# A change to a kernel

A Trainium2 kernel in raw Bass for eight cores. Each change is traced through the code before it is run; then its result is given, and at the end why.

## The inputs

From the reference program:

~~~python
D_MODEL = 2048
BATCH = 1
SEQ = 16384
DEPTH = 1
DEC_BATCH = 16
DEC_SEQ = 64
D_A = D_MODEL // 2
D_B = D_MODEL - D_A
CONV_A_W = 3
CONV_B_W = 31
D_IN = 3 * D_A + 2 * D_B
D_FF = 5632
EPS = 1e-6
def setup_inputs(seed: int = 0) -> dict:
    key = jax.random.key(seed)
    ks = jax.random.split(key, 20)
    f32 = jnp.float32
    nrm = lambda k, shape, scale: jax.random.normal(k, shape, f32) * scale
    gain = lambda k, shape: 1.0 + 0.01 * jax.random.normal(k, shape, f32)
    return {
        "x_prompt": nrm(ks[0], (BATCH, SEQ, D_MODEL), 1.0),
        "x_sample": nrm(ks[1], (DEC_BATCH, DEC_SEQ, D_MODEL), 1.0),
        "state_conv_a": nrm(ks[2], (DEPTH, DEC_BATCH, CONV_A_W - 1, D_A), 1.0),
        "state_conv_b": nrm(ks[3], (DEPTH, DEC_BATCH, CONV_B_W - 1, D_B), 1.0),
        "ffn1_norm": gain(ks[4], (DEPTH, D_MODEL)),
        "ffn1_w_gate": nrm(ks[5], (DEPTH, D_MODEL, D_FF), D_MODEL ** -0.5),
        "ffn1_w_up": nrm(ks[6], (DEPTH, D_MODEL, D_FF), D_MODEL ** -0.5),
        "ffn1_w_down": nrm(ks[7], (DEPTH, D_FF, D_MODEL), D_FF ** -0.5),
        "mix_norm": gain(ks[8], (DEPTH, D_MODEL)),
        "w_in": nrm(ks[9], (DEPTH, D_MODEL, D_IN), D_MODEL ** -0.5),
        "conv_a_w": nrm(ks[10], (DEPTH, CONV_A_W, D_A), CONV_A_W ** -0.5),
        "conv_b_w": nrm(ks[11], (DEPTH, CONV_B_W, D_B), CONV_B_W ** -0.5),
        "conv_b_bias": nrm(ks[12], (DEPTH, D_B), 0.01),
        "conv_b_ln_g": gain(ks[13], (DEPTH, D_B)),
        "conv_b_ln_b": nrm(ks[14], (DEPTH, D_B), 0.01),
        "w_out": nrm(ks[15], (DEPTH, D_A + D_B, D_MODEL), (D_A + D_B) ** -0.5),
        "ffn2_norm": gain(ks[16], (DEPTH, D_MODEL)),
        "ffn2_w_gate": nrm(ks[17], (DEPTH, D_MODEL, D_FF), D_MODEL ** -0.5),
        "ffn2_w_up": nrm(ks[18], (DEPTH, D_MODEL, D_FF), D_MODEL ** -0.5),
        "ffn2_w_down": nrm(ks[19], (DEPTH, D_FF, D_MODEL), D_FF ** -0.5),
        "final_norm": gain(jax.random.fold_in(key, 99), (D_MODEL,)),
    }
~~~

## The kernel

This version passes the check below. Parts that the changes do not touch are left out, as marked.

~~~python
import contextlib
import numpy as np
import concourse.bass as bass
import concourse.mybir as mybir
from concourse.bass_utils import run_bass_kernel_spmd
F32 = mybir.dt.float32
BF16 = mybir.dt.bfloat16
AF = mybir.ActivationFunctionType
ALU = mybir.AluOpType
P = 128
NCORES = 8
NPASS = 3
HALO = 32
SMP = 64
SA = 2
SB = 30
WA = 3
WB = 31
EPS = 1e-6
NW1 = 6
NW2 = 5
NBANK = 8
NEXT = 4
class Sig:
    def __init__(self, step=1):
        self.step, self.n, self.value, self.handle = step, 0, {}, None
    def up(self, *key):
        self.n += self.step
        assert self.value.setdefault(key, self.n) == self.n, key
        return self.handle, self.step
    def at(self, *key):
        return self.handle, self.value.get(key, 1) if self.handle is None else self.value[key]
    def end(self):
        return self.handle, max(self.value.values(), default=1)
class Blank:
    def op(self, *a, **k):
        return self
    wait_ge = then_inc = matmul = transpose = activation = tensor_tensor = tensor_scalar = op
    scalar_tensor_tensor = tensor_copy = memset = reciprocal = dma_start = op
def build_program(D, FF, G, T):
    KC = D // P
    FC = FF // P
    NG = FC // G
    DA = D // 2
    CA = DA // P
    NCW = WA + WB + 3
    HN = T // 2
    NWIN = 5 * CA
# ... lines 49 to 61 left out
    ob_d = dt("ob", [CA, 3, P, SB], F32, kind="ExternalOutput").ap()
    x1_d = dt("x1", [NPASS, P, KC, T], F32, kind="Internal").ap()
    ym_d = dt("ym", [NPASS, P, KC, T], BF16, kind="Internal").ap()
    EXB = 3 * SB + T
    EXA = 3 * SA + T
    es = contextlib.ExitStack()
    sb = lambda name, shape, d: es.enter_context(nc.sbuf_tensor(name, shape, d))
    x = sb("x", [P, KC, T], F32)
    h = sb("h", [P, KC, T], BF16)
    ym = sb("ymix", [P, KC, T], BF16)
    actb = sb("actb", [P, G, T], BF16)
    w1 = sb("w1", [P, NW1, KC * P], BF16)
    w2 = sb("w2", [P, NW2, G * P], BF16)
    cvo = sb("cvo", [P, CA, T], F32)
    ext = sb("ext", [P, NEXT * EXB], F32)
    exa = sb("exa", [P, EXA], F32)
    tmp = sb("tmp", [P, 4, HN], F32)
    sqt = sb("sqt", [P, 2, HN], F32)
    acc = sb("acc", [P, T], F32)
    rstd = sb("rstd", [P, T], F32)
    yst = sb("yst", [P, 2, T], BF16)
    nw = sb("nws", [P, 4, KC], F32)
    cw = sb("cws", [P, CA, NCW], F32)
    ones = sb("ones", [P, P], F32)
    stb = sb("stb", [P, CA, SB], F32)
    sta = sb("sta", [P, CA, SA], F32)
    sinb = sb("sinb", [P, CA, 2, SB], F32)
    sina = sb("sina", [P, CA, 2, SA], F32)
    osta = sb("osta", [P, CA, 3, SA], F32)
    bank = [es.enter_context(nc.psum_tensor(f"bank{i}", [P, 512], F32)) for i in range(NBANK)]
    lsum, lsq, lt0, lt1 = (ext[:, i * T:(i + 1) * T] for i in range(4))
    mm, act, dve = Sig(), Sig(), Sig()
    w1_in = [Sig(16) for _ in range(NW1)]
    w2_in = [Sig(16) for _ in range(NW2)]
    cst = Sig(16)
    x_in = [Sig(16) for _ in range(KC)]
    x_out = [Sig(16) for _ in range(KC)]
    ym_in = [Sig(16) for _ in range(4)]
    ym_out = [Sig(16) for _ in range(2)]
    ob_out = [Sig(16) for _ in range(NEXT)]
    oa_out = Sig(16)
    sigs = {"mm": mm, "act": act, "dve": dve, "cst": cst, "oa_out": oa_out}
    for name, many in (("w1_in", w1_in), ("w2_in", w2_in), ("x_in", x_in), ("x_out", x_out), ("ym_in", ym_in),
                       ("ym_out", ym_out), ("ob_out", ob_out)):
        for i, s in enumerate(many):
            sigs[f"{name}{i}"] = s
    bank_of = {}
# ... lines 109 to 111 left out
    def half2(p):
        ln = (T - own2[p]) // 2
        return [(own2[p], ln), (own2[p] + ln, ln)]
# ... lines 115 to 120 left out
    def cols(nid, n):
        return half1[n] if nid[0] in ("n1", "n2") else half2(nid[1])[n]
    def norm_before(nid):
        i = norms.index(nid)
        return norms[i - 1] if i else None
    def sq_no(nid, d, n):
        k = [(dd, nn) for dd, nn in sq_order(nid) if dd > 0].index((d, n))
        return norms.index(nid) * 2 * (KC - 1) + k
    def sq_order(nid):
        if nid[0] == "n1":
            return [(d, n) for d in range(KC) for n in range(2)]
        if nid[0] == "n3":
            return tail_order(KC, 4)
        return tail_order(KC, NW2)
    def tail_order(count, tail):
        out = [(d, n) for d in range(count - tail) for n in range(2)]
        return out + [(d, n) for n in range(2) for d in range(count - tail, count)]
    def lead_order(j0, count, lead):
        out = [(j, n) for n in range(2) for j in range(j0, j0 + lead)]
        return out + [(j, n) for j in range(j0 + lead, j0 + count) for n in range(2)]
    def ffn_order(g):
        return lead_order(g * G, G, 2 if g == 0 else 0)
    def down_order(g):
        return tail_order(KC, NW2 if g == NG - 1 else 0)
    def segments(p, S):
        if p < NPASS - 1:
            segs = [(0, T, "zero" if p == 0 else "carry")]
        else:
            segs = [(0, T - 2 * SMP, "carry"), (T - 2 * SMP, SMP, "in0"), (T - SMP, SMP, "in1")]
        out, eo = [], 0
        for s0, ln, kd in segs:
            out.append((s0, ln, kd, eo))
            eo += S + ln
        return out
    def pieces(n, segs):
        n0, nl = half1[n]
        res = []
        for sg in segs:
            a, b = max(n0, sg[0]), min(n0 + nl, sg[0] + sg[1])
            if a < b:
                res.append((a - n0, b - a, a, sg))
        return res
    def own_steps(p):
        return {1: 24, 2: 24, 3: 24, 4: 18, 5: 18, 6: 24}
    TAPS_M = sum(own_steps(0).values())
    TAPS = CA * WB
    J_TAP = 2
    TAP_J = 8
    J_LN = J_TAP + (TAPS - TAPS_M + TAP_J - 1) // TAP_J
    def prog_pe(e):
        user = [None] * NBANK
        count = {"group": 0, "w1": 0, "w2": 0}
        def take(key, freed_by, freed_at):
            i = count["group"] % NBANK
            count["group"] += 1
            if user[i]:
                e.wait_ge(*user[i][0].at(*user[i][1]))
            user[i] = (freed_by, freed_at)
            bank_of[key] = i
            return bank[i]
        def group(key, ps, n0, nl, lhs, rhs, nk, stepwise=None):
            for k in range(nk):
                if stepwise is not None:
                    e.wait_ge(*stepwise(k))
                t = e.matmul(ps[:, 0:nl], lhsT=lhs(k), rhs=rhs[:, k, n0:n0 + nl], start=(k == 0), stop=(k == nk - 1))
            t.then_inc(*mm.up(*key))
        def w1_tile(i, first):
            if first:
                e.wait_ge(*w1_in[i % NW1].at(i))
            return lambda k: w1[:, i % NW1, k * P:(k + 1) * P]
        def w2_tile(i, first):
            if first:
                e.wait_ge(*w2_in[i % NW2].at(i))
            return lambda k: w2[:, i % NW2, k * P:(k + 1) * P]
        def norm_sum(nid, n):
            n0, nl = cols(nid, n)
            ps = take(("ones", nid, n), act, ("sd", nid, n))
            e.wait_ge(*dve.at("acc", nid, KC - 1, n))
            e.matmul(ps[:, 0:nl], lhsT=ones[:], rhs=acc[:, n0:n0 + nl], start=True, stop=True).then_inc(*mm.up("ones", nid, n))
        def ln_sum(q, n):
            n0, nl = half1[n]
            for name, src in (("lsum", lsum), ("lsq", lsq)):
                ps = take((name, q, n), dve, ("lmean", q, n) if name == "lsum" else ("lvar", q, n))
                e.wait_ge(*dve.at(name, q, CA - 1))
                e.matmul(ps[:, 0:nl], lhsT=ones[:], rhs=src[:, n0:n0 + nl], start=True, stop=True).then_inc(*mm.up(name, q, n))
        def ffn(p, f, q, nid_end):
            halves = half1 if f == 0 else half2(p)
            nid = ("n1", p) if f == 0 else ("n3", p)
            w0 = count["w1"]
            for g in range(NG):
                for j, n in ffn_order(g):
                    n0, nl = halves[n]
                    for s, name, freed in ((0, "gate", act), (1, "up", dve)):
                        i = w0 + 2 * j + s
                        ps = take((name, p, f, j, n), freed, ("silu" if s == 0 else "act", p, f, j, n))
                        lhs = w1_tile(i, n == 0)
                        step = (lambda k: dve.at("h", nid, k, n)) if j == 0 and s == 0 else None
                        group((name, p, f, j, n), ps, n0, nl, lhs, h, KC, step)
                        w1_last[i] = (name, p, f, j, n)
                        if f == 1 and j == 0 and n == 0 and s == 0:
                            norm_sum(("n3", p), 1)
                    if q is not None and n == 1 and j == J_LN + 5:
                        ln_sum(q, 0)
                        ln_sum(q, 1)
                v0 = count["w2"]
                for i, (d, n) in enumerate(down_order(g)):
                    n0, nl = halves[n]
                    ps = take(("down", p, f, g, d, n), dve, ("down", p, f, g, d, n))
# ... lines 229 to 278 left out
    def act_square(e, nid, d, n):
# ... lines 280 to 284 left out
        else:
            e.wait_ge(*dve.at("down", nid[1], 0 if nid[0] == "n2" else 1, NG - 1, d, n))
        if d == 0:
            if norm_before(nid):
                e.wait_ge(*mm.at("ones", norm_before(nid), 1))
            dst = acc[:, n0:n0 + nl]
        else:
# ... lines 292 to 294 left out
            dst = sqt[:, k % 2, 0:nl]
        e.activation(out=dst, in_=x[:, d, n0:n0 + nl], func=AF.Square).then_inc(*act.up("sq", nid, d, n))
    def act_root(e, nid, n):
        n0, nl = cols(nid, n)
        prev = norm_before(nid)
        if prev:
            e.wait_ge(*dve.at("y" if prev[0] == "nf" else "h", prev, KC - 1, 1))
        e.wait_ge(*mm.at("ones", nid, n))
        e.activation(out=rstd[:, n0:n0 + nl], in_=bank[bank_of[("ones", nid, n)]][:, 0:nl], func=AF.Sqrt,
                     scale=1.0 / D, bias=EPS).then_inc(*act.up("sd", nid, n))
    def act_ffn(e, p, f, q, nid_end):
        halves = half1 if f == 0 else half2(p)
        k, before = 0, []
        for g in range(NG):
            for j, n in ffn_order(g):
                n0, nl = halves[n]
                e.wait_ge(*mm.at("gate", p, f, j, n))
                if k >= 2:
                    e.wait_ge(*dve.at("act", p, f, *before[k - 2]))
                elif f == 0 and p > 0 or f == 1 and p == 0:
                    e.wait_ge(*dve.at("glu", p - 1 if f == 0 else NPASS - 1, CA - 1, 1))
                elif f == 1:
                    e.wait_ge(*dve.at("act", p - 1, 1, FC - 1, 1))
                before.append((j, n))
                e.activation(out=tmp[:, k % 2, 0:nl], in_=bank[bank_of[("gate", p, f, j, n)]][:, 0:nl],
                             func=AF.Silu).then_inc(*act.up("silu", p, f, j, n))
                k += 1
                if q is not None:
                    act_ln(e, q, j, n)
            if g == NG - 1:
                for i, (d, n) in enumerate(down_order(g)):
                    act_square(e, nid_end, d, n)
                    if i == 2 * (KC - NW2) + NW2 + 1:
                        act_root(e, nid_end, 0)
    def act_ln(e, q, j, n):
        c = 2 * (j - J_LN) + n
        if 0 <= c < CA:
            e.wait_ge(*dve.at("tap", q, CA - 1, WB - 1, 1))
            if c == 0 and q == NPASS - 1:
                for s in range(NEXT):
                    e.wait_ge(*ob_out[s].end())
            if c >= 3:
                e.wait_ge(*dve.at("lsq", q, c - 2))
            e.activation(out=(lsq if c == 0 else lt0 if c % 2 else lt1), in_=cvo[:, c, :],
                         func=AF.Square).then_inc(*act.up("lsqr", q, c))
        if j == J_LN + 7:
            n0, nl = half1[n]
            e.wait_ge(*dve.at("lvar", q, n))
            e.activation(out=lt0[:, n0:n0 + nl], in_=lt1[:, n0:n0 + nl], func=AF.Sqrt,
                         bias=EPS).then_inc(*act.up("lsd", q, n))
        c = j - (J_LN + 9)
        if 0 <= c < CA and n == 1:
            e.wait_ge(*dve.at("lcv", q, c))
            e.wait_ge(*(ym_out[c % 2].at(q, c - 2, 1) if c >= 2 else ym_out[c % 2].at(q, CA - 2 + c, 0)))
            e.activation(out=yst[:, c % 2, :], in_=cvo[:, c, :], func=AF.Silu, scale=cw[:, c, WA + WB + 1:WA + WB + 2],
                         bias=cw[:, c, WA + WB + 2:WA + WB + 3]).then_inc(*act.up("yb", q, c))
    def act_mixer(e, p):
        act_root(e, ("n2", p), 1)
        for c in range(CA):
            for n, (n0, nl) in enumerate(half1):
                e.wait_ge(*mm.at("g", p, c, n))
                e.wait_ge(*(dve.at("glu", p, c - 1, n) if c else dve.at("act", p, 0, FC - 1, 1)))
                e.activation(out=tmp[:, n, 0:nl], in_=bank[bank_of[("g", p, c, n)]][:, 0:nl],
                             func=AF.Sigmoid).then_inc(*act.up("sig", p, c, n))
                e.wait_ge(*mm.at("C", p, c, n))
                if c or p:
                    e.wait_ge(*dve.at("ya", p if c else p - 1, c - 1 if c else CA - 1, n))
                e.activation(out=tmp[:, 2 + n, 0:nl], in_=bank[bank_of[("C", p, c, n)]][:, 0:nl],
                             func=AF.Identity).then_inc(*act.up("cc", p, c, n))
            if p + 1 < NPASS and c in (4, 5):
                for d in range((c - 4) * KC // 2, (c - 3) * KC // 2):
                    for n in range(2):
                        act_square(e, ("n1", p + 1), d, n)
            if p + 1 < NPASS and c == 6:
                act_root(e, ("n1", p + 1), 0)
                act_root(e, ("n1", p + 1), 1)
# ... lines 371 to 386 left out
    def dve_add(e, nid, d, n):
        n0, nl = cols(nid, n)
        e.wait_ge(*act.at("sq", nid, d, n))
        if d > 0:
            k = sq_no(nid, d, n)
            if d > 1:
                e.wait_ge(*dve.at("acc", nid, d - 1, n))
            e.tensor_tensor(out=acc[:, n0:n0 + nl], in0=acc[:, n0:n0 + nl], in1=sqt[:, k % 2, 0:nl],
                            op=ALU.add).then_inc(*dve.up("acc", nid, d, n))
            dve.value[("sqadd", k)] = dve.value[("acc", nid, d, n)]
    def dve_rstd(e, nid, n):
        n0, nl = cols(nid, n)
        e.wait_ge(*act.at("sd", nid, n))
        e.reciprocal(out=rstd[:, n0:n0 + nl], in_=rstd[:, n0:n0 + nl]).then_inc(*dve.up("rstd", nid, n))
        e.wait_ge(*dve.at("rstd", nid, n))
    def dve_h(e, nid, d0, d1, n):
        n0, nl = cols(nid, n)
        for d in range(d0, d1):
            if d == 0:
                if nid[0] == "n1" and nid[1] > 0:
                    e.wait_ge(*mm.at("b", nid[1] - 1, CA - 1, n))
                elif nid[0] == "n2":
                    e.wait_ge(*mm.at("up", nid[1], 0, FC - 1, 1))
                elif nid[0] == "n3":
                    e.wait_ge(*(mm.at("up", nid[1] - 1, 1, FC - 1, 1) if nid[1] else mm.at("b", NPASS - 1, CA - 1, 1)))
            g = nw[:, gain[nid[0]], d:d + 1]
            e.scalar_tensor_tensor(out=h[:, d, n0:n0 + nl], in0=x[:, d, n0:n0 + nl], scalar=g, in1=rstd[:, n0:n0 + nl],
                                   op0=ALU.mult, op1=ALU.mult).then_inc(*dve.up("h", nid, d, n))
    def dve_down(e, p, f, g, d, n):
        n0, nl = (half1 if f == 0 else half2(p))[n]
        xs = x[:, d, n0:n0 + nl]
        e.wait_ge(*mm.at("down", p, f, g, d, n))
        if g > 0:
            e.wait_ge(*dve.at("down", p, f, g - 1, d, n))
        e.scalar_tensor_tensor(out=xs, in0=bank[bank_of[("down", p, f, g, d, n)]][:, 0:nl], scalar=0.5, in1=xs,
                               op0=ALU.mult, op1=ALU.add).then_inc(*dve.up("down", p, f, g, d, n))
    def taps(e, q, first, count):
        last = q == NPASS - 1
        for t in range(first, min(first + count, TAPS)):
            c, k = divmod(t, WB)
            b = (c % NEXT) * EXB
            if last:
                ln, e1 = T - 2 * SMP, SB + T - 2 * SMP
                two = [(ext[:, b + k:b + k + ln], cvo[:, c, 0:ln]),
                       (ext[:, b + e1:b + e1 + 2 * (SB + SMP)].rearrange("p (s w) -> p s w", w=SB + SMP)[:, :, k:k + SMP],
                        cvo[:, c, ln:T].rearrange("p (s w) -> p s w", w=SMP))]
            else:
                two = [(ext[:, b + i * HN + k:b + i * HN + k + HN], cvo[:, c, i * HN:(i + 1) * HN]) for i in range(2)]
            for i, (src, dst) in enumerate(two):
                if k == 0:
                    e.wait_ge(*dve.at("past", q, c))
                    e.wait_ge(*dve.at("glu", q, c, 1))
                    if i == 0 and q > 0:
                        e.wait_ge(*act.at("yb", q - 1, c))
                    e.tensor_scalar(out=dst, in0=src, scalar1=cw[:, c, WA:WA + 1], scalar2=cw[:, c, WA + WB:WA + WB + 1],
                                    op0=ALU.mult, op1=ALU.add).then_inc(*dve.up("tap", q, c, k, i))
                else:
                    e.wait_ge(*dve.at("tap", q, c, k - 1, i))
                    e.scalar_tensor_tensor(out=dst, in0=src, scalar=cw[:, c, WA + k:WA + k + 1], in1=dst, op0=ALU.mult,
                                           op1=ALU.add).then_inc(*dve.up("tap", q, c, k, i))
    def dve_ln(e, q, j, n):
        k = j - J_TAP
        if 0 <= k and TAPS_M + k * TAP_J < TAPS:
            taps(e, q, TAPS_M + k * TAP_J + n * (TAP_J // 2), TAP_J // 2)
        if j == J_LN:
            if n == 0 and q == NPASS - 1:
                for s in range(NEXT):
                    e.wait_ge(*ob_out[s].end())
            for c in range(1 + 4 * n, min(5 + 4 * n, CA)):
                e.wait_ge(*dve.at("tap", q, CA - 1, WB - 1, 1))
                if c > 1:
                    e.wait_ge(*dve.at("lsum", q, c - 1))
                e.tensor_tensor(out=lsum, in0=cvo[:, 0, :] if c == 1 else lsum, in1=cvo[:, c, :],
                                op=ALU.add).then_inc(*dve.up("lsum", q, c))
        c = 2 * (j - J_LN) + n - 1
        if 0 < c < CA:
            e.wait_ge(*act.at("lsqr", q, c))
            if c > 1:
                e.wait_ge(*dve.at("lsq", q, c - 1))
            e.tensor_tensor(out=lsq, in0=lsq, in1=(lt0 if c % 2 else lt1), op=ALU.add).then_inc(*dve.up("lsq", q, c))
        if j == J_LN + 6:
            n0, nl = half1[n]
            e.wait_ge(*mm.at("lsum", q, n))
            e.wait_ge(*mm.at("lsum", q, 1))
            e.tensor_scalar(out=lsum[:, n0:n0 + nl], in0=bank[bank_of[("lsum", q, n)]][:, 0:nl], scalar1=1.0 / DA,
                            scalar2=None, op0=ALU.mult).then_inc(*dve.up("lmean", q, n))
            e.wait_ge(*dve.at("lmean", q, n))
            e.tensor_tensor(out=lt0[:, n0:n0 + nl], in0=lsum[:, n0:n0 + nl], in1=lsum[:, n0:n0 + nl],
                            op=ALU.mult).then_inc(*dve.up("lmsq", q, n))
            e.wait_ge(*dve.at("lmsq", q, n))
            e.wait_ge(*mm.at("lsq", q, n))
            e.scalar_tensor_tensor(out=lt1[:, n0:n0 + nl], in0=bank[bank_of[("lsq", q, n)]][:, 0:nl], scalar=1.0 / DA,
                                   in1=lt0[:, n0:n0 + nl], op0=ALU.mult, op1=ALU.subtract).then_inc(*dve.up("lvar", q, n))
        if j == J_LN + 8:
            n0, nl = half1[n]
            e.wait_ge(*act.at("lsd", q, n))
            e.wait_ge(*mm.at("lsq", q, 1))
            e.reciprocal(out=lsq[:, n0:n0 + nl], in_=lt0[:, n0:n0 + nl]).then_inc(*dve.up("lrs", q, n))
        c = j - (J_LN + 9)
        if 0 <= c < CA and n == 0:
            e.wait_ge(*dve.at("lrs", q, 1))
            e.tensor_tensor(out=cvo[:, c, :], in0=cvo[:, c, :], in1=lsum, op=ALU.subtract).then_inc(*dve.up("lc", q, c))
            e.wait_ge(*dve.at("lc", q, c))
            e.tensor_tensor(out=cvo[:, c, :], in0=cvo[:, c, :], in1=lsq, op=ALU.mult).then_inc(*dve.up("lcv", q, c))
    def dve_ffn(e, p, f, q, nid_end):
        halves = half1 if f == 0 else half2(p)
        nid = ("n1", p) if f == 0 else ("n3", p)
        k = 0
        for g in range(NG):
            for j, n in ffn_order(g):
                n0, nl = halves[n]
                if g == 0 and j == 0 and n == 0 and not (nid == ("n1", 0)):
                    if nid[0] == "n3":
                        dve_rstd(e, nid, 1)
                    dve_h(e, nid, 0, KC, 1)
                e.wait_ge(*act.at("silu", p, f, j, n))
                e.wait_ge(*mm.at("up", p, f, j, n))
                e.tensor_tensor(out=actb[:, j - g * G, n0:n0 + nl], in0=tmp[:, k % 2, 0:nl],
                                in1=bank[bank_of[("up", p, f, j, n)]][:, 0:nl], op=ALU.mult).then_inc(*dve.up("act", p, f, j, n))
                k += 1
                if q is not None:
                    dve_ln(e, q, j, n)
            for i, (d, n) in enumerate(down_order(g)):
                dve_down(e, p, f, g, d, n)
                if g < NG - 1:
                    continue
                if i >= 1:
                    dve_add(e, nid_end, *down_order(g)[i - 1])
                r = i - (2 * (KC - NW2) + NW2)
                if r == 2:
                    dve_rstd(e, nid_end, 0)
                if r >= 2:
                    dve_out(e, nid_end, 5 * (r - 2), min(KC, 5 * (r - 1)) if r < NW2 - 1 else KC, 0)
            if g == NG - 1:
                dve_add(e, nid_end, *down_order(g)[-1])
    def dve_out(e, nid, d0, d1, n):
        if nid[0] != "nf":
            return dve_h(e, nid, d0, d1, n)
        n0, nl = cols(nid, n)
        for d in range(d0, d1):
            e.wait_ge(*act.at("sq", nid, d, n))
            e.scalar_tensor_tensor(out=x[:, d, n0:n0 + nl], in0=x[:, d, n0:n0 + nl], scalar=nw[:, 3, d:d + 1],
                                   in1=rstd[:, n0:n0 + nl], op0=ALU.mult, op1=ALU.mult).then_inc(*dve.up("y", nid, d, n))
    def dve_mixer(e, p):
        segb, sega = segments(p, SB), segments(p, SA)
        done = 0
        for c in range(CA):
            b = (c % NEXT) * EXB
            if p == NPASS - 1 and c >= NEXT:
                e.wait_ge(*ob_out[c % NEXT].at(c - NEXT, 2))
            elif p > 0 and c < NEXT:
                e.wait_ge(*dve.at("lcv", p - 1, CA - 1))
            for i, (s0, ln, kd, eo) in enumerate(segb):
                dst = ext[:, b + eo:b + eo + SB]
                if kd == "zero":
                    t = e.memset(dst, 0.0)
                else:
                    if kd == "carry":
                        e.wait_ge(*dve.at("keep", p - 1, c))
                    t = e.tensor_copy(out=dst, in_=stb[:, c, :] if kd == "carry" else sinb[:, c, int(kd[-1]), :])
            t.then_inc(*dve.up("past", p, c))
# ... lines 548 to 554 left out
            for n in range(2):
                if c == 0 and n == 0:
                    dve_rstd_second(e, p)
                if c == CA - 1 and n == 1 and p + 1 < NPASS:
                    dve_h(e, ("n1", p + 1), 0, KC, 0)
                e.wait_ge(*act.at("sig", p, c, n))
                pcs = pieces(n, segb)
                for i, (bo, ln, tc, sg) in enumerate(pcs):
                    ec = b + sg[3] + SB + (tc - sg[0])
                    t = e.tensor_tensor(out=ext[:, ec:ec + ln], in0=bank[bank_of[("u", p, c, n)]][:, bo:bo + ln],
                                        in1=tmp[:, n, bo:bo + ln], op=ALU.mult)
                t.then_inc(*dve.up("glu", p, c, n))
                e.wait_ge(*act.at("cc", p, c, n))
                e.wait_ge(*mm.at("v", p, c, n))
                pcs = pieces(n, sega)
                for i, (bo, ln, tc, sg) in enumerate(pcs):
                    ec = sg[3] + SA + (tc - sg[0])
                    t = e.tensor_tensor(out=exa[:, ec:ec + ln], in0=bank[bank_of[("v", p, c, n)]][:, bo:bo + ln],
                                        in1=tmp[:, 2 + n, bo:bo + ln], op=ALU.mult)
                t.then_inc(*dve.up("cv", p, c, n))
# ... lines 575 to 589 left out
                if n == 0:
                    if c >= 2:
                        e.wait_ge(*ym_out[c % 2].at(p, c - 2, 0))
                    elif p > 0:
                        e.wait_ge(*ym_out[c % 2].at(p - 1, CA - 2 + c, 1))
                n0, nl = half1[n]
                e.tensor_tensor(out=yst[:, c % 2, n0:n0 + nl], in0=tmp[:, 2 + n, 0:nl],
                                in1=bank[bank_of[("b", p, c, n)]][:, 0:nl], op=ALU.mult).then_inc(*dve.up("ya", p, c, n))
                if c in own_steps(p):
                    m = own_steps(p)[c] // 2
                    taps(e, p, done, m)
                    done += m
            e.wait_ge(*dve.at("glu", p, c, 1))
            if p < NPASS - 1:
                e.tensor_copy(out=stb[:, c, :], in_=ext[:, b + T:b + T + SB])
                e.tensor_copy(out=sta[:, c, :], in_=exa[:, T:T + SA]).then_inc(*dve.up("keep", p, c))
            else:
                for i, (s0, ln, kd, eo) in enumerate(sega):
                    t = e.tensor_copy(out=osta[:, c, i, :], in_=exa[:, eo + ln:eo + ln + SA])
                t.then_inc(*dve.up("keep", p, c))
            if p + 1 < NPASS and c in (4, 5):
                for d in range((c - 4) * KC // 2, (c - 3) * KC // 2):
# ... lines 612 to 616 left out
    def dve_rstd_second(e, p):
        dve_rstd(e, ("n2", p), 1)
        dve_h(e, ("n2", p), 0, KC, 1)
    def prog_dve(e):
        e.memset(ones[:], 1.0).then_inc(*dve.up("ones"))
        e.wait_ge(*cst.end())
        for d, n in sq_order(("n1", 0)):
            dve_add(e, ("n1", 0), d, n)
        for n in range(2):
            dve_rstd(e, ("n1", 0), n)
            dve_h(e, ("n1", 0), 0, KC, n)
        for p in range(NPASS):
            dve_ffn(e, p, 0, p - 1 if p else None, ("n2", p))
            dve_mixer(e, p)
        for p in range(NPASS):
            order = sq_order(("n3", p))
            for i, (d, n) in enumerate(order):
                n0, nl = half2(p)[n]
                e.wait_ge(*mm.at("out", p, d, n))
                if i % 2 == 0 or i >= 2 * (KC - 4):
                    e.wait_ge(*x_in[d].at("x1", p))
                e.tensor_tensor(out=x[:, d, n0:n0 + nl], in0=bank[bank_of[("out", p, d, n)]][:, 0:nl],
                                in1=x[:, d, n0:n0 + nl], op=ALU.add).then_inc(*dve.up("out", p, d, n))
                if i >= 1:
                    dve_add(e, ("n3", p), *order[i - 1])
                r = i - (2 * (KC - 4) + 4)
                if r == 2:
                    dve_rstd(e, ("n3", p), 0)
                if r >= 2:
                    dve_h(e, ("n3", p), 8 * (r - 2), 8 * (r - 1), 0)
            dve_add(e, ("n3", p), *order[-1])
            dve_ffn(e, p, 1, NPASS - 1 if p == 0 else None, ("nf", p))
            dve_rstd(e, ("nf", p), 1)
            dve_out(e, ("nf", p), 0, KC, 1)
    def prog_pool(e):
        count = {"w1": 0, "w2": 0}
        def load1(src):
            i = count["w1"]
            count["w1"] += 1
            if i >= NW1:
                e.wait_ge(*mm.at(*w1_last[i - NW1]))
            e.dma_start(out=w1[:, i % NW1, :], in_=src).then_inc(*w1_in[i % NW1].up(i))
        def load2(src):
            i = count["w2"]
            count["w2"] += 1
            if i >= NW2:
                e.wait_ge(*mm.at(*w2_last[i - NW2]))
            e.dma_start(out=w2[:, i % NW2, :], in_=src).then_inc(*w2_in[i % NW2].up(i))
        def ffn(f):
            for g in range(NG):
                for j in range(g * G, (g + 1) * G):
                    load1(wgu[f][j, 0])
                    load1(wgu[f][j, 1])
                for d in range(KC):
                    load2(wdn[f][g * KC + d])
        for p in range(NPASS):
            ffn(0)
            for i in range(NWIN):
                load1(win[i])
        for p in range(NPASS):
            for d in range(KC):
                load1(wout[d])
            ffn(1)
    def prog_sp(e):
        e.dma_start(out=nw[:].rearrange("p a k -> p (a k)"), in_=nw_d).then_inc(*cst.up(0))
        e.dma_start(out=cw[:].rearrange("p c k -> p (c k)"), in_=cw_d).then_inc(*cst.up(1))
        e.dma_start(out=sinb[:].rearrange("p c s k -> p (c s k)"), in_=sb_d).then_inc(*cst.up(2))
        e.dma_start(out=sina[:].rearrange("p c s k -> p (c s k)"), in_=sa_d).then_inc(*cst.up(3))
        for d in range(KC):
            e.dma_start(out=x[:, d, :], in_=xin[0, :, d, :]).then_inc(*x_in[d].up("n1", 0))
        for p in range(NPASS):
# ... lines 688 to 692 left out
            for c in range(CA):
                if c < 4:
                    for d in range(4 * c, 4 * c + 4):
                        e.wait_ge(*dve.at("h", ("n2", p), d, 1))
                        e.wait_ge(*x_out[d].at("x1", p))
                        if p + 1 < NPASS:
# ... lines 699 to 703 left out
                if p == NPASS - 1:
                    e.wait_ge(*dve.at("glu", p, c, 1))
                    for i, (s0, ln, kd, eo) in enumerate(segments(p, SB)):
                        a = (c % NEXT) * EXB + eo + ln
                        e.dma_start(out=ob_d[c, i], in_=ext[:, a:a + SB]).then_inc(*ob_out[c % NEXT].up(c, i))
                e.wait_ge(*dve.at("ya", p, c, 1))
                e.dma_start(out=ym_d[p, :, c, :], in_=yst[:, c % 2, :]).then_inc(*ym_out[c % 2].up(p, c, 0))
            if p == NPASS - 1:
                e.wait_ge(*dve.at("keep", p, CA - 1))
                e.dma_start(out=oa_d, in_=osta[:].rearrange("p c s k -> p (c s k)")).then_inc(*oa_out.up(0))
        for p in range(NPASS):
# ... lines 715 to 718 left out
            for d in range(KC):
                e.wait_ge(*dve.at("y", ("nf", p), d, 1))
                a = own2[p]
                e.dma_start(out=y_d[p, :, d, a:T], in_=x[:, d, a:T]).then_inc(*x_out[d].up("y", p))
# ... lines 723 to 725 left out
                    e.dma_start(out=x[:, d, :], in_=x1_d[p + 1, :, d, :]).then_inc(*x_in[d].up("x1", p + 1))
        for d in range(KC):
            e.wait_ge(*x_out[d].end())
        for s in range(NEXT):
            e.wait_ge(*ob_out[s].end())
        e.wait_ge(*oa_out.end())
    def store_yb(e, q):
        for c in range(CA):
            e.wait_ge(*act.at("yb", q, c))
            e.dma_start(out=ym_d[q, :, CA + c, :], in_=yst[:, c % 2, :]).then_inc(*ym_out[c % 2].up(q, c, 1))
    def load_ym(e, p):
        for s in range(2):
            e.wait_ge(*ym_out[s].at(p, CA - 2 + s, 1))
        if p:
            e.wait_ge(*mm.at("out", p - 1, KC - 1, 1))
        for i in range(4):
            e.dma_start(out=ym[:, 4 * i:4 * i + 4, :], in_=ym_d[p, :, 4 * i:4 * i + 4, :]).then_inc(*ym_in[i].up(p))
    for prog in (prog_pe, prog_act, prog_dve, prog_pool, prog_sp):
        prog(Blank())
    for name, s in sigs.items():
        s.n, s.handle = 0, es.enter_context(nc.semaphore(name))
# ... lines 747 to 749 left out
            def _(e):
                prog_pe(e)
            @block.scalar
            def _(e):
                prog_act(e)
            @block.vector
            def _(e):
                prog_dve(e)
            @block.gpsimd
            def _(e):
                prog_pool(e)
            @block.sync
            def _(e):
                prog_sp(e)
    return nc
def prep_inputs(inp, G):
# ... lines 766 to 768 left out
    SEQ, D = xp.shape
    KC = D // P
    DA = D // 2
    CA = DA // P
    FC = inp["ffn1_w_gate"].shape[-1] // P
    NG = FC // G
    PT = SEQ // NCORES
    T = (HALO + PT + 2 * SMP) // NPASS
    assert NPASS * T == HALO + PT + 2 * SMP and xs.shape[0] == 2 * NCORES and xs.shape[1] == SMP
    def tiles(W):
        n = W.shape[1] // P
        return f(W.reshape(KC, P, n, P).transpose(2, 1, 0, 3).reshape(n, P, KC * P))
# ... lines 781 to 811 left out
def assemble(results, dims):
# ... lines 813 to 817 left out
    CA = DA // P
# ... lines 819 to 829 left out
    return (yp, ys, cap, cbp, cas, cbs)
def pick_group(FC):
    for g in (11, 8, 4, 2, 1):
        if FC % g == 0:
            return g
    return 1
def kernel(**inputs):
    D = inputs["x_prompt"].shape[-1]
    FF = inputs["ffn1_w_gate"].shape[-1]
    G = pick_group(FF // P)
    maps, dims = prep_inputs(inputs, G)
    nc = build_program(D, FF, G, dims[-1])
    res = run_bass_kernel_spmd(nc, maps, core_ids=list(range(NCORES)))
    return assemble(res.results, dims)
~~~

## The check

Each version is built for the chip and then run in the instruction-level simulator with its race detector on. The run must end, and the outputs must be finite and agree with the reference within bounds. A version can fail by a data race, a semaphore race, a deadlock, NaN or inf, wrong values, a read of memory that it has not written, or a refusal by the build. The simulator fills memory that was never written with NaN and refuses most reads of bytes that still belong to an earlier tile. The race detector takes semaphore waits and drains, with what follows from them, as order. Queue order serves between TensorE's matmuls and transposes, except in the row-tile case below; on another engine it does not order a compute instruction's write after an earlier compute instruction's read, whatever the distance. It also counts as data races, when nothing orders them, two engines on one PSUM bank and 32-partition quadrant, reads included; two matmuls from different row tiles of one tiling mode into one bank and quadrant; and two Pool instructions in which different Q7 cores both read or both write the same 16 partitions, the cores being counted from each operand's start partition. A wait on an engine's compute instruction covers its earlier compute instructions. Most reads of SBUF or PSUM bytes last written under another tensor's name are refused, padding included.

## Change 1, to the kernel above

~~~diff
--- before.py
+++ after.py
@@ -20,7 +20,6 @@
 NW1 = 6
 NW2 = 5
 NBANK = 8
-NEXT = 4
 class Sig:
     def __init__(self, step=1):
         self.step, self.n, self.value, self.handle = step, 0, {}, None
@@ -72,8 +71,7 @@
     actb = sb("actb", [P, G, T], BF16)
     w1 = sb("w1", [P, NW1, KC * P], BF16)
     w2 = sb("w2", [P, NW2, G * P], BF16)
-    cvo = sb("cvo", [P, CA, T], F32)
-    ext = sb("ext", [P, NEXT * EXB], F32)
+    rows = sb("rows", [P, CA + 3, EXB], F32)
     exa = sb("exa", [P, EXA], F32)
     tmp = sb("tmp", [P, 4, HN], F32)
     sqt = sb("sqt", [P, 2, HN], F32)
@@ -89,7 +87,8 @@
     sina = sb("sina", [P, CA, 2, SA], F32)
     osta = sb("osta", [P, CA, 3, SA], F32)
     bank = [es.enter_context(nc.psum_tensor(f"bank{i}", [P, 512], F32)) for i in range(NBANK)]
-    lsum, lsq, lt0, lt1 = (ext[:, i * T:(i + 1) * T] for i in range(4))
+    cvo = [rows[:, (c - 1) % (CA + 1), 0:T] for c in range(CA)]
+    lsum, lsq, lt0, lt1 = rows[:, CA - 1, 0:T], rows[:, CA + 1, 0:T], rows[:, CA + 2, 0:T], exa[:, 0:T]
     mm, act, dve = Sig(), Sig(), Sig()
     w1_in = [Sig(16) for _ in range(NW1)]
     w2_in = [Sig(16) for _ in range(NW2)]
@@ -98,7 +97,7 @@
     x_out = [Sig(16) for _ in range(KC)]
     ym_in = [Sig(16) for _ in range(4)]
     ym_out = [Sig(16) for _ in range(2)]
-    ob_out = [Sig(16) for _ in range(NEXT)]
+    ob_out = [Sig(16) for _ in range(CA)]
     oa_out = Sig(16)
     sigs = {"mm": mm, "act": act, "dve": dve, "cst": cst, "oa_out": oa_out}
     for name, many in (("w1_in", w1_in), ("w2_in", w2_in), ("x_in", x_in), ("x_out", x_out), ("ym_in", ym_in),
@@ -160,13 +159,26 @@
             if a < b:
                 res.append((a - n0, b - a, a, sg))
         return res
-    def own_steps(p):
-        return {1: 24, 2: 24, 3: 24, 4: 18, 5: 18, 6: 24}
-    TAPS_M = sum(own_steps(0).values())
     TAPS = CA * WB
     J_TAP = 2
-    TAP_J = 8
-    J_LN = J_TAP + (TAPS - TAPS_M + TAP_J - 1) // TAP_J
+    def taps_mixer(q, c, n):
+        if q < NPASS - 1:
+            return {1: (3, 3), 2: (4, 3), 3: (4, 3), 4: (0, 3), 5: (0, 3), 6: (2, 2)}.get(c, (0, 0))
+        return {1: (3, 2), 2: (3, 3), 3: (3, 3), 4: (3, 3), 5: (3, 3), 6: (3, 3)}.get(c, (0, 0))
+    def taps_tile(q, j):
+        return 6 if j >= J_TAP else 0
+    def taps_down(q, g):
+        return 0 if g > 1 else 2 if q < NPASS - 1 else 1
+    def norm_tile(q):
+        t = 2 * sum(sum(taps_mixer(q, c, 0)) for c in range(CA))
+        for j in range(FC):
+            if t >= TAPS:
+                return j
+            t += taps_tile(q, j)
+            if (j + 1) % G == 0:
+                t += KC * taps_down(q, j // G)
+    J_LN = [norm_tile(q) for q in range(NPASS)]
+    assert max(J_LN) + 9 + CA - 1 < FC
     def prog_pe(e):
         user = [None] * NBANK
         count = {"group": 0, "w1": 0, "w2": 0}
@@ -219,7 +231,7 @@
                         w1_last[i] = (name, p, f, j, n)
                         if f == 1 and j == 0 and n == 0 and s == 0:
                             norm_sum(("n3", p), 1)
-                    if q is not None and n == 1 and j == J_LN + 5:
+                    if q is not None and n == 1 and j == J_LN[q] + 5:
                         ln_sum(q, 0)
                         ln_sum(q, 1)
                 v0 = count["w2"]
@@ -327,26 +339,23 @@
                     if i == 2 * (KC - NW2) + NW2 + 1:
                         act_root(e, nid_end, 0)
     def act_ln(e, q, j, n):
-        c = 2 * (j - J_LN) + n
+        c = 2 * (j - J_LN[q]) + n
         if 0 <= c < CA:
-            e.wait_ge(*dve.at("tap", q, CA - 1, WB - 1, 1))
-            if c == 0 and q == NPASS - 1:
-                for s in range(NEXT):
-                    e.wait_ge(*ob_out[s].end())
+            e.wait_ge(*all_taps(q))
             if c >= 3:
                 e.wait_ge(*dve.at("lsq", q, c - 2))
-            e.activation(out=(lsq if c == 0 else lt0 if c % 2 else lt1), in_=cvo[:, c, :],
+            e.activation(out=(lsq if c == 0 else lt0 if c % 2 else lt1), in_=cvo[c],
                          func=AF.Square).then_inc(*act.up("lsqr", q, c))
-        if j == J_LN + 7:
+        if j == J_LN[q] + 7:
             n0, nl = half1[n]
             e.wait_ge(*dve.at("lvar", q, n))
             e.activation(out=lt0[:, n0:n0 + nl], in_=lt1[:, n0:n0 + nl], func=AF.Sqrt,
                          bias=EPS).then_inc(*act.up("lsd", q, n))
-        c = j - (J_LN + 9)
+        c = j - (J_LN[q] + 9)
         if 0 <= c < CA and n == 1:
             e.wait_ge(*dve.at("lcv", q, c))
             e.wait_ge(*(ym_out[c % 2].at(q, c - 2, 1) if c >= 2 else ym_out[c % 2].at(q, CA - 2 + c, 0)))
-            e.activation(out=yst[:, c % 2, :], in_=cvo[:, c, :], func=AF.Silu, scale=cw[:, c, WA + WB + 1:WA + WB + 2],
+            e.activation(out=yst[:, c % 2, :], in_=cvo[c], func=AF.Silu, scale=cw[:, c, WA + WB + 1:WA + WB + 2],
                          bias=cw[:, c, WA + WB + 2:WA + WB + 3]).then_inc(*act.up("yb", q, c))
     def act_mixer(e, p):
         act_root(e, ("n2", p), 1)
@@ -420,51 +429,54 @@
             e.wait_ge(*dve.at("down", p, f, g - 1, d, n))
         e.scalar_tensor_tensor(out=xs, in0=bank[bank_of[("down", p, f, g, d, n)]][:, 0:nl], scalar=0.5, in1=xs,
                                op0=ALU.mult, op1=ALU.add).then_inc(*dve.up("down", p, f, g, d, n))
-    def taps(e, q, first, count):
+    def taps(e, q, done, count):
         last = q == NPASS - 1
-        for t in range(first, min(first + count, TAPS)):
+        for t in range(done["taps"], min(done["taps"] + count, TAPS)):
+            done["taps"] += 1
             c, k = divmod(t, WB)
-            b = (c % NEXT) * EXB
             if last:
                 ln, e1 = T - 2 * SMP, SB + T - 2 * SMP
-                two = [(ext[:, b + k:b + k + ln], cvo[:, c, 0:ln]),
-                       (ext[:, b + e1:b + e1 + 2 * (SB + SMP)].rearrange("p (s w) -> p s w", w=SB + SMP)[:, :, k:k + SMP],
-                        cvo[:, c, ln:T].rearrange("p (s w) -> p s w", w=SMP))]
+                parts = [(rows[:, c, k:k + ln], cvo[c][:, 0:ln]),
+                         (rows[:, c, e1:e1 + 2 * (SB + SMP)].rearrange("p (s w) -> p s w", w=SB + SMP)[:, :, k:k + SMP],
+                          cvo[c][:, ln:T].rearrange("p (s w) -> p s w", w=SMP))]
             else:
-                two = [(ext[:, b + i * HN + k:b + i * HN + k + HN], cvo[:, c, i * HN:(i + 1) * HN]) for i in range(2)]
-            for i, (src, dst) in enumerate(two):
+                parts = [(rows[:, c, k:k + T], cvo[c])]
+            for i, (src, dst) in enumerate(parts):
                 if k == 0:
                     e.wait_ge(*dve.at("past", q, c))
                     e.wait_ge(*dve.at("glu", q, c, 1))
-                    if i == 0 and q > 0:
-                        e.wait_ge(*act.at("yb", q - 1, c))
+                    if i == 0 and c > 0:
+                        e.wait_ge(*dve.at("tap", q, c - 1, WB - 1, len(parts) - 1))
+                        if last:
+                            e.wait_ge(*ob_out[c - 1].end())
+                        else:
+                            e.wait_ge(*dve.at("keep", q, c - 1))
                     e.tensor_scalar(out=dst, in0=src, scalar1=cw[:, c, WA:WA + 1], scalar2=cw[:, c, WA + WB:WA + WB + 1],
                                     op0=ALU.mult, op1=ALU.add).then_inc(*dve.up("tap", q, c, k, i))
                 else:
                     e.wait_ge(*dve.at("tap", q, c, k - 1, i))
                     e.scalar_tensor_tensor(out=dst, in0=src, scalar=cw[:, c, WA + k:WA + k + 1], in1=dst, op0=ALU.mult,
                                            op1=ALU.add).then_inc(*dve.up("tap", q, c, k, i))
-    def dve_ln(e, q, j, n):
-        k = j - J_TAP
-        if 0 <= k and TAPS_M + k * TAP_J < TAPS:
-            taps(e, q, TAPS_M + k * TAP_J + n * (TAP_J // 2), TAP_J // 2)
-        if j == J_LN:
+    def all_taps(q):
+        return dve.at("tap", q, CA - 1, WB - 1, 1 if q == NPASS - 1 else 0)
+    def dve_ln(e, q, done, j, n):
+        taps(e, q, done, taps_tile(q, j) // 2)
+        if j == J_LN[q]:
             if n == 0 and q == NPASS - 1:
-                for s in range(NEXT):
-                    e.wait_ge(*ob_out[s].end())
+                e.wait_ge(*ob_out[CA - 1].end())
             for c in range(1 + 4 * n, min(5 + 4 * n, CA)):
-                e.wait_ge(*dve.at("tap", q, CA - 1, WB - 1, 1))
+                e.wait_ge(*all_taps(q))
                 if c > 1:
                     e.wait_ge(*dve.at("lsum", q, c - 1))
-                e.tensor_tensor(out=lsum, in0=cvo[:, 0, :] if c == 1 else lsum, in1=cvo[:, c, :],
+                e.tensor_tensor(out=lsum, in0=cvo[0] if c == 1 else lsum, in1=cvo[c],
                                 op=ALU.add).then_inc(*dve.up("lsum", q, c))
-        c = 2 * (j - J_LN) + n - 1
+        c = 2 * (j - J_LN[q]) + n - 1
         if 0 < c < CA:
             e.wait_ge(*act.at("lsqr", q, c))
             if c > 1:
                 e.wait_ge(*dve.at("lsq", q, c - 1))
             e.tensor_tensor(out=lsq, in0=lsq, in1=(lt0 if c % 2 else lt1), op=ALU.add).then_inc(*dve.up("lsq", q, c))
-        if j == J_LN + 6:
+        if j == J_LN[q] + 6:
             n0, nl = half1[n]
             e.wait_ge(*mm.at("lsum", q, n))
             e.wait_ge(*mm.at("lsum", q, 1))
@@ -477,18 +489,18 @@
             e.wait_ge(*mm.at("lsq", q, n))
             e.scalar_tensor_tensor(out=lt1[:, n0:n0 + nl], in0=bank[bank_of[("lsq", q, n)]][:, 0:nl], scalar=1.0 / DA,
                                    in1=lt0[:, n0:n0 + nl], op0=ALU.mult, op1=ALU.subtract).then_inc(*dve.up("lvar", q, n))
-        if j == J_LN + 8:
+        if j == J_LN[q] + 8:
             n0, nl = half1[n]
             e.wait_ge(*act.at("lsd", q, n))
             e.wait_ge(*mm.at("lsq", q, 1))
             e.reciprocal(out=lsq[:, n0:n0 + nl], in_=lt0[:, n0:n0 + nl]).then_inc(*dve.up("lrs", q, n))
-        c = j - (J_LN + 9)
+        c = j - (J_LN[q] + 9)
         if 0 <= c < CA and n == 0:
             e.wait_ge(*dve.at("lrs", q, 1))
-            e.tensor_tensor(out=cvo[:, c, :], in0=cvo[:, c, :], in1=lsum, op=ALU.subtract).then_inc(*dve.up("lc", q, c))
+            e.tensor_tensor(out=cvo[c], in0=cvo[c], in1=lsum, op=ALU.subtract).then_inc(*dve.up("lc", q, c))
             e.wait_ge(*dve.at("lc", q, c))
-            e.tensor_tensor(out=cvo[:, c, :], in0=cvo[:, c, :], in1=lsq, op=ALU.mult).then_inc(*dve.up("lcv", q, c))
-    def dve_ffn(e, p, f, q, nid_end):
+            e.tensor_tensor(out=cvo[c], in0=cvo[c], in1=lsq, op=ALU.mult).then_inc(*dve.up("lcv", q, c))
+    def dve_ffn(e, p, f, q, done, nid_end):
         halves = half1 if f == 0 else half2(p)
         nid = ("n1", p) if f == 0 else ("n3", p)
         k = 0
@@ -505,10 +517,12 @@
                                 in1=bank[bank_of[("up", p, f, j, n)]][:, 0:nl], op=ALU.mult).then_inc(*dve.up("act", p, f, j, n))
                 k += 1
                 if q is not None:
-                    dve_ln(e, q, j, n)
+                    dve_ln(e, q, done, j, n)
             for i, (d, n) in enumerate(down_order(g)):
                 dve_down(e, p, f, g, d, n)
                 if g < NG - 1:
+                    if q is not None and (taps_down(q, g) == 2 or n == 1):
+                        taps(e, q, done, min(taps_down(q, g), 1))
                     continue
                 if i >= 1:
                     dve_add(e, nid_end, *down_order(g)[i - 1])
@@ -527,17 +541,15 @@
             e.wait_ge(*act.at("sq", nid, d, n))
             e.scalar_tensor_tensor(out=x[:, d, n0:n0 + nl], in0=x[:, d, n0:n0 + nl], scalar=nw[:, 3, d:d + 1],
                                    in1=rstd[:, n0:n0 + nl], op0=ALU.mult, op1=ALU.mult).then_inc(*dve.up("y", nid, d, n))
-    def dve_mixer(e, p):
+    def dve_mixer(e, p, done):
         segb, sega = segments(p, SB), segments(p, SA)
-        done = 0
+        done["taps"] = 0
         for c in range(CA):
-            b = (c % NEXT) * EXB
-            if p == NPASS - 1 and c >= NEXT:
-                e.wait_ge(*ob_out[c % NEXT].at(c - NEXT, 2))
-            elif p > 0 and c < NEXT:
+            if p > 0 and c == 0:
                 e.wait_ge(*dve.at("lcv", p - 1, CA - 1))
+                e.wait_ge(*act.at("yb", p - 1, CA - 1))
             for i, (s0, ln, kd, eo) in enumerate(segb):
-                dst = ext[:, b + eo:b + eo + SB]
+                dst = rows[:, c, eo:eo + SB]
                 if kd == "zero":
                     t = e.memset(dst, 0.0)
                 else:
@@ -560,10 +572,11 @@
                 e.wait_ge(*act.at("sig", p, c, n))
                 pcs = pieces(n, segb)
                 for i, (bo, ln, tc, sg) in enumerate(pcs):
-                    ec = b + sg[3] + SB + (tc - sg[0])
-                    t = e.tensor_tensor(out=ext[:, ec:ec + ln], in0=bank[bank_of[("u", p, c, n)]][:, bo:bo + ln],
+                    ec = sg[3] + SB + (tc - sg[0])
+                    t = e.tensor_tensor(out=rows[:, c, ec:ec + ln], in0=bank[bank_of[("u", p, c, n)]][:, bo:bo + ln],
                                         in1=tmp[:, n, bo:bo + ln], op=ALU.mult)
                 t.then_inc(*dve.up("glu", p, c, n))
+                taps(e, p, done, taps_mixer(p, c, n)[0])
                 e.wait_ge(*act.at("cc", p, c, n))
                 e.wait_ge(*mm.at("v", p, c, n))
                 pcs = pieces(n, sega)
@@ -595,13 +608,10 @@
                 n0, nl = half1[n]
                 e.tensor_tensor(out=yst[:, c % 2, n0:n0 + nl], in0=tmp[:, 2 + n, 0:nl],
                                 in1=bank[bank_of[("b", p, c, n)]][:, 0:nl], op=ALU.mult).then_inc(*dve.up("ya", p, c, n))
-                if c in own_steps(p):
-                    m = own_steps(p)[c] // 2
-                    taps(e, p, done, m)
-                    done += m
+                taps(e, p, done, taps_mixer(p, c, n)[1])
             e.wait_ge(*dve.at("glu", p, c, 1))
             if p < NPASS - 1:
-                e.tensor_copy(out=stb[:, c, :], in_=ext[:, b + T:b + T + SB])
+                e.tensor_copy(out=stb[:, c, :], in_=rows[:, c, T:T + SB])
                 e.tensor_copy(out=sta[:, c, :], in_=exa[:, T:T + SA]).then_inc(*dve.up("keep", p, c))
             else:
                 for i, (s0, ln, kd, eo) in enumerate(sega):
@@ -618,6 +628,7 @@
         dve_rstd(e, ("n2", p), 1)
         dve_h(e, ("n2", p), 0, KC, 1)
     def prog_dve(e):
+        done = {"taps": 0}
         e.memset(ones[:], 1.0).then_inc(*dve.up("ones"))
         e.wait_ge(*cst.end())
         for d, n in sq_order(("n1", 0)):
@@ -626,8 +637,8 @@
             dve_rstd(e, ("n1", 0), n)
             dve_h(e, ("n1", 0), 0, KC, n)
         for p in range(NPASS):
-            dve_ffn(e, p, 0, p - 1 if p else None, ("n2", p))
-            dve_mixer(e, p)
+            dve_ffn(e, p, 0, p - 1 if p else None, done, ("n2", p))
+            dve_mixer(e, p, done)
         for p in range(NPASS):
             order = sq_order(("n3", p))
             for i, (d, n) in enumerate(order):
@@ -645,7 +656,7 @@
                 if r >= 2:
                     dve_h(e, ("n3", p), 8 * (r - 2), 8 * (r - 1), 0)
             dve_add(e, ("n3", p), *order[-1])
-            dve_ffn(e, p, 1, NPASS - 1 if p == 0 else None, ("nf", p))
+            dve_ffn(e, p, 1, NPASS - 1 if p == 0 else None, done, ("nf", p))
             dve_rstd(e, ("nf", p), 1)
             dve_out(e, ("nf", p), 0, KC, 1)
     def prog_pool(e):
@@ -704,8 +715,8 @@
                 if p == NPASS - 1:
                     e.wait_ge(*dve.at("glu", p, c, 1))
                     for i, (s0, ln, kd, eo) in enumerate(segments(p, SB)):
-                        a = (c % NEXT) * EXB + eo + ln
-                        e.dma_start(out=ob_d[c, i], in_=ext[:, a:a + SB]).then_inc(*ob_out[c % NEXT].up(c, i))
+                        a = eo + ln
+                        e.dma_start(out=ob_d[c, i], in_=rows[:, c, a:a + SB]).then_inc(*ob_out[c].up(i))
                 e.wait_ge(*dve.at("ya", p, c, 1))
                 e.dma_start(out=ym_d[p, :, c, :], in_=yst[:, c % 2, :]).then_inc(*ym_out[c % 2].up(p, c, 0))
             if p == NPASS - 1:
@@ -726,7 +737,7 @@
                     e.dma_start(out=x[:, d, :], in_=x1_d[p + 1, :, d, :]).then_inc(*x_in[d].up("x1", p + 1))
         for d in range(KC):
             e.wait_ge(*x_out[d].end())
-        for s in range(NEXT):
+        for s in range(CA):
             e.wait_ge(*ob_out[s].end())
         e.wait_ge(*oa_out.end())
     def store_yb(e, q):
~~~

### Trace

1. The diff, hunk by hunk:
- `NEXT` goes.
- `cvo` and `ext` become `rows` [P, CA+3, EXB].
- `cvo[c]` is row (c-1) % 9; `lsum`, `lsq`, `lt0` are rows 7, 9, 10; `lt1` is `exa[:, 0:T]`.
- `ob_out` becomes CA semaphores.
- `own_steps`, `TAPS_M`, `TAP_J` give way to `taps_mixer`, `taps_tile`, `taps_down`, `norm_tile`; `J_LN` is now a list per pass.
- PE `ln_sum`, `act_ln` and `dve_ln` use `J_LN[q]`.
- `taps` keeps a counter in `done`, uses one full-width part except in the last pass, and has new waits at k = 0.
- `dve_ffn` puts taps among the downs of groups 0 and 1.
- `dve_mixer` waits once at c = 0, writes `rows[:, c]`, and taps after "glu" and after "ya".
- SP stores `ob` from `rows` with `ob_out[c].up(i)` and ends over CA semaphores.

2. Sizes. D = 2048 gives KC = 16, CA = 8, FC = 44, G = 11, NG = 4. T = (32 + 2048 + 128)/3 = 736, EXB = 826, EXA = 742. The new rows take 11·826·4 = 36344 bytes per partition; the old pair took 23552 + 13216 = 36768, so space shrinks. `exa[:, 0:736]` fits in 742, and a tap reads at most k + T = 766 of 826.

3. Does a convolution overwrite input still needed? Tile c reads row c and writes row c-1 (tile 0 writes row 8). Row c-1 was read by tile c-1's taps, closed by `dve.at("tap", q, c - 1, WB - 1, len(parts) - 1)`; by the copy to `stb`, closed by `dve.at("keep", q, c - 1)`; and in the last pass by DMA, closed by `ob_out[c - 1].end()`, which is 48 after three stores.

4. Can those waits stand ahead of their own producers on VectorE? For q < 2 the mixer taps are 12, 14, 14, 6, 6, 8 for c = 1..6, total 60. Tap 31 (tile 1) comes at c = 3, after keep 0; tap 62 is not reached in the mixer. For q = 2 the counts are 10 and then 12 five times, total 70: tile 1 starts at c = 3 and tile 2 (tap 62) at c = 6. Their "past" and "glu" are earlier in the program, and the `ob` stores of c = 0 and 1 depend on "glu" and "ya" of tiles already passed. No cycle appears in the printed lines.

5. Is scratch reused too early? `lsum` in row 7 overwrites tile 7's input: it waits for `all_taps(q)`, and in the last pass for `ob_out[CA - 1].end()`. A wait on an engine's compute instruction covers its earlier compute instructions, so the `stb` copy of row 7 is covered too. ScalarE writes `lt1` in `exa` only after `all_taps(q)`, later on VectorE than "keep". The next mixer waits for "lcv" and "yb" of tile CA-1 before it writes `rows`, which covers row 8 and the others. The exa history lines in `dve_mixer` are left out; "lsd" was already awaited by VectorE before "lrs", so the `lt1` read is over by then.

6. `norm_tile` by hand, q = 0 and 1: t = 60; j = 2..10 adds 54 → 114, down group 0 adds 32 → 146; j = 11..21 adds 66 → 212, plus 32 → 244; j = 22 → 250; j = 23 returns. `J_LN` = 23. For q = 2: t = 70; → 124, +16 = 140; → 206, +16 = 222; j = 22..26 → 228, 234, 240, 246, 252; j = 27 returns. `J_LN` = [23, 23, 27], and 27 + 9 + 7 = 43 < 44 holds the assertion. The loop in `dve_ffn` issues the same numbers: one tap per down at 2, one on n == 1 at 1.

7. Where do the normalization's steps fall against group edges? Groups hold j = 0..10, 11..21, 22..32, 33..43. For `J_LN` = 23, `ln_sum` follows j = 28 and "lmean"/"lvar" come at j = 29, both in group 2. For `J_LN` = 27, `ln_sum` follows j = 32, n = 1, the last tile of group 2, while "lmean"/"lvar" come at j = 33, the first of group 3. Between them lies the whole down phase of group 2.

8. Does that phase need the sums' banks? PE `ln_sum(q, 0)` and `ln_sum(q, 1)` take four consecutive banks of eight, call them b..b+3, with users freed by `("lmean", q, n)` and `("lvar", q, n)`. Next, in the same program, is `for i, (d, n) in enumerate(down_order(g))` with `ps = take(("down", p, f, g, d, n), ...)`. Downs 1 to 4 take b+4..b+7, freed by "silu" and "act" of earlier tiles. Down 5 takes b again, and `take` issues `e.wait_ge(*user[i][0].at(*user[i][1]))`, a wait for `("lmean", 2, 0)`.

9. Can VectorE reach "lmean" first? In `dve_ffn` the order after j = 32 is all 32 `dve_down` of group 2, each starting with `e.wait_ge(*mm.at("down", p, f, g, d, n))`; only then group 3, j = 33, whose `dve_ln` holds `if j == J_LN[q] + 6`. VectorE stops at down 5, waiting for TensorE, which waits for "lmean". Each wait is in program order ahead of what the other needs, and no other engine increments `dve` or `mm`.

10. Is this path run? `dve_ffn(e, p, 1, NPASS - 1 if p == 0 else None, ...)` shows q = 2 in the second FFN's pass 0. The matching PE call is in left-out lines, but its "lsum" sums must be produced there for `mm.at("lsum", q, n)` to be met. Could a "down" borrow outside the eight banks? `take` has `count["group"] % NBANK` only, so no.

11. The first version had a constant 17: `ln_sum` after j = 22, "lmean" at 23, inside one group. The change thus moves one pair across an edge.

12. Weighing: the row reuse, the riskiest for races, is closed by the tap, keep and `ob_out` waits. The bank cycle is certain on every schedule: TensorE waits for "lmean" at the fifth down of group 2, VectorE for that down. The forecast is a run that stops there, in the second FFN of pass 0.

Verdict before the run: it deadlocks (chance of passing: 3 in 100).

### Result

The version deadlocked.

~~~text
DeadlockException: Deadlock detected!
simulate(): machine quiescent with 5 timeline(s) still parked — deadlock:
  Core 0: PE waits for DVE, DVE waits for PE.
  Core 0: PE is stuck at I-22647 (EventSemaphore, just before kernel.py:197): dve (Sem102) is 2705 and must be >= 2735. DVE I-44711 (TensorScalarPtr, kernel.py:430) would add 1, but comes 2 instructions after I-44709, where DVE is stuck; 921 more instructions would add to it.
  Core 0: DVE is stuck at I-44709 (EventSemaphore, just before kernel.py:430): mm (Sem100) is 1410 and must be >= 1411. PE I-22659 (Matmult, kernel.py:197) would add 1, but comes 12 instructions after I-22647, where PE is stuck; 785 more instructions would add to it.
  Core 0: ACT is stuck at I-37074 (EventSemaphore, just before kernel.py:331): mm (Sem100) is 1410 and must be >= 1439. PE I-22659 (Matmult, kernel.py:197) would add 1, but comes 12 instructions after I-22647, where PE is stuck; 785 more instructions would add to it.
  Core 0: SP is stuck at I-49682 (EventSemaphore, just before kernel.py:746): act (Sem101) is 708 and must be >= 719. ACT I-37076 (Activation, kernel.py:331) would add 1, but comes 2 instructions after I-37074, where ACT is stuck; 377 more instructions would add to it.
  Core 0: PL is stuck at I-48534 (EventSemaphore, just before kernel.py:675): mm (Sem100) is 1410 and must be >= 1412. PE I-22659 (Matmult, kernel.py:197) would add 1, but comes 12 instructions after I-22647, where PE is stuck; 785 more instructions would add to it.
~~~

## Trying a fix

Steps 7 to 9 found it. PE at 2705 needs 2735, `("lmean", 2, 0)`: 28 remaining downs, "act" of j = 33 and "lmean" make 30. DVE needs 1411, the fifth down. The repair issues the sums after tile (33, 0), beyond the down phase, whatever `J_LN[q]` is.

~~~diff
--- before.py
+++ after.py
@@ -232,5 +232,5 @@
                         if f == 1 and j == 0 and n == 0 and s == 0:
                             norm_sum(("n3", p), 1)
-                    if q is not None and n == 1 and j == J_LN[q] + 5:
+                    if q is not None and n == 0 and j == J_LN[q] + 6:
                         ln_sum(q, 0)
                         ln_sum(q, 1)
~~~

VectorE waits for the sums only after "act" of the same tile, so all downs are done. The next tile (33, 1) takes two other banks; a sum bank is first wanted by (34, 1), after "lmean" and "lvar" of n = 0 are reachable. For `J_LN` = 23 the sums come at j = 29, inside a group. Bank numbers shift locally but `take` guards them. The main risk is a race in the reused rows that the deadlock hid. Chance of passing: 92 in 100.

The patched version passed the check.

The run confirms that the deadlock is gone and that the reused rows raise no race; it was not made on a chip. The patch cures the fault: the sums and "lmean" of n = 0 now follow the same tile, and "lmean" and "lvar" of n = 1 follow the next tile of the same group, so no down phase can part them. Tile (33, 0) is the place for `J_LN` = 27 alone. For `J_LN` = 23 the sums follow tile (29, 0), ahead of the down phase of group 2 and not beyond it. It gives up the lead of one tile that TensorE's sums had over VectorE's wait for them, in all three passes. The printed lines show no other place to mend.

## Why change 1 failed

The rule comes from the code: `take` may wait only for a release that the other engine reaches without the group being taken or a later one. The sums hold four of eight banks until "lmean" and "lvar". Before the change the pair kept this rule only because its fixed tiles fell inside one group. A chip should hang too, since the Trainium skill (Debugging Trainium Hangs) counts unsatisfiable semaphore waits among causes of hangs.

The trace in hindsight. The forecast was right, and by the real cause: steps 6 to 9 decided it.

Step 2 is false in "a tap reads at most k + T = 766 of 826": that holds for the first two passes only. In the last pass the two-segment source starts at e1 = 638 and spans 188, so reads end at 826, still inside the row.

Step 10 rested on left-out PE lines for the call with q = 2; the stuck instructions settle that it runs. The trace named no second fault, and none appeared. The failing run stopped before the last pass's normalization ended, so it exercised the row reuse of steps 3 to 5 only in part; the patched version keeps those lines and passed.

To carry over. When a schedule index becomes computed, check for each pass that a PSUM group and the instruction that frees its bank do not straddle a phase that cycles through the same banks and that the freeing engine must finish first.
